# A change to a kernel

A Trainium2 kernel in raw Bass. Each change is traced through the code before it is run; then its result is given, and at the end why.

## The inputs

From the reference program:

~~~python
D_MODEL = 1024
BATCH = 1
SEQ = 256
DEPTH = 2
HEAD_DIM = 64
ROPE_THETA = 500000.0
ROT_DIM = HEAD_DIM // 4
GRID_W = 64
EPS = 1e-6
NEG_INF = -1e30
QBLK = 128
A_HEADS = 3 * D_MODEL // (4 * HEAD_DIM)
A_WIDTH = A_HEADS * HEAD_DIM
A_PATTERNS = ((128, 1), (512, 4), (2048, 16))
B_GROUP_DIM = 64
B_GROUPS = D_MODEL // (4 * B_GROUP_DIM)
B_WIDTH = B_GROUPS * B_GROUP_DIM
B_CHUNK = 128
EVEN_IN = 3 * A_WIDTH + 2 * B_WIDTH
C_HEADS = D_MODEL // (2 * HEAD_DIM)
C_Q_RANK = D_MODEL // 4
C_KV_RANK = D_MODEL // 8
C_NOPE = HEAD_DIM
C_ROPE = HEAD_DIM // 2
C_V = HEAD_DIM
D_HEADS = D_MODEL // (2 * HEAD_DIM)
D_KV_HEADS = 2
D_GROUP = D_HEADS // D_KV_HEADS
D_THETA = 10000.0
ODD_IN = C_Q_RANK + C_KV_RANK + C_ROPE + (D_HEADS + 2 * D_KV_HEADS) * HEAD_DIM
N_EXPERTS = 16
EC_FACTOR = 2
EXPERT_FF = 512
N_Q_HEADS = 8
N_KV_HEADS = 2
GROUP = N_Q_HEADS // N_KV_HEADS
WINDOW = 128
ATTN_BLOCK = WINDOW
Q_WIDTH = N_Q_HEADS * HEAD_DIM
KV_WIDTH = N_KV_HEADS * HEAD_DIM
def setup_inputs(seed=0):
    out = dict(first_inputs(seed))
    for name, value in second_inputs(seed + 1).items():
        if name != "x":
            out[name + "_2"] = value
    return out
def setup_inputs(seed=0):
    import zlib
    import numpy as np
    out = dict(_drawn_inputs(seed))
    spreads = {}
    factors = {'even_gmlp_norm': 2.966,
     'even_b_spatial': 2.881,
     'odd_cq_norm': 8.0,
     'odd_ckv_norm': 8.0,
     'odd_dq_norm': 8.0,
     'odd_dk_norm': 8.0,
     'norm_ffn1_2': 4.677,
     'norm_mix_2': 3.495,
     'norm_ffn2_2': 5.541,
     'attn_sinks_2': 18.126,
     'conv_ln_g_2': 22.343,
     'conv_ln_b_2': 23.126,
     'gate_a_b_2': 51.319,
     'gate_x_b_2': 33.801,
     'norm_final_2': 22.141,
     'conv_b_b_2': 8.0,
     'lru_conv_b_2': 4.944,
     'rel_bias_2': 3.226}
    for name, (base, spread) in spreads.items():
        noise = np.random.default_rng([zlib.crc32(name.encode()), seed]).standard_normal(out[name].shape)
        drawn = base * np.exp(spread * noise) if base else spread * noise
        out[name] = jnp.asarray(drawn.astype(out[name].dtype))
    for name, factor in factors.items():
        out[name] = (out[name] * factor).astype(out[name].dtype)
    return out
~~~

## The kernel

This version passes the check below. Parts that the changes do not touch are left out, as marked.

~~~python
from contextlib import ExitStack
import concourse.bass as bass
import numpy as np
from concourse import mybir
F32 = mybir.dt.float32
F32R = mybir.dt.float32r
ACT = mybir.ActivationFunctionType
ALU = mybir.AluOpType
AX = mybir.AxisListType
P = 128
T = 256
NT = T // P
D = 1024
KD = D // P
# ... lines 15 to 21 left out
FT = FF // P
UNITS = 3 * FT
UNIT = SLOT // 4
NEAR = 64
# ... lines 26 to 47 left out
    at, out = 0, {}
# ... lines 49 to 55 left out
def build(nc, stream, ahead, params, consts, buckets, final_rows, x_in, out):
    ctx = ExitStack()
    with ctx:
        def sb(name, shape, dt=F32):
            return ctx.enter_context(nc.sbuf_tensor(name, shape, dt))
        def sem(name):
            return ctx.enter_context(nc.semaphore(name))
        ring = sb("ring", [P, RING, SLOT])
        x = sb("x", [P, NT, D])
        xn_base = nc.sbuf_base
        xn = sb("xn", [P, NT, D])
        hT_base = nc.sbuf_base
        hT = sb("hT", [P, KD, T])
        cat_base = nc.sbuf_base
        cat = sb("cat", [P, NT, D])
        cat_tail = sb("cat_tail", [P, SLOT // 2])
        par = sb("par", [P, NPARAM])
        con = sb("con", [P, NCONST])
        work_base = nc.sbuf_base
        work = sb("work", [P, 14848])
        stat = sb("stat", [P, 256])
        kept_base = nc.sbuf_base
        kept_slot = sb("kept_slot", [P, SLOT])
        bank = [ctx.enter_context(nc.psum_tensor(f"bank{i}", [P, 512], F32)) for i in range(8)]
        spread = nc.dram_tensor("spread", [8, SPAN], F32)
        def pc(name):
            return par[:, PCOL[name][0]:PCOL[name][1]]
        def cc(name):
            return con[:, CCOL[name][0]:CCOL[name][1]]
        ident, flip = cc("ident"), cc("flip")
        gains = pc("gains").rearrange("p (n k) -> p n k", k=KD)
        W = work
        def region(at, shape):
            n = int(np.prod(shape))
            ap = W[:, at:at + n]
            if len(shape) == 2:
                return ap.rearrange("p (a b) -> p a b", a=shape[0])
            if len(shape) == 3:
                return ap.rearrange("p (a b c) -> p a b c", a=shape[0], b=shape[1])
            return ap
        def part(name, base, at, shape):
            return nc.alloc_sbuf_tensor_at(name, [P] + shape, F32R, offset=base + 4 * at)
        hT_hi = part("hT_hi", hT_base, 0, [KD, T])
# ... lines 99 to 104 stand in the diff
                     for b, (base, at) in enumerate(((kept_base, 0), (kept_base, 2 * UNIT), (work_base, 12352)))]
        rec_left = part("rec_left", work_base, 2048, [KD, T])
        TMP = 14848 - 3072
        PROBS = {"a": region(8704, (3, 2, NT * T)), "c": region(9728, (3, 2, NT * T)), "s": region(TMP, (3, 2, NT * T))}
        PROBS_T = {"a": region(11776, (2, 2 * NT * T)), "s": region(9728, (2, 2 * NT * T)), "c": cat}
        const_in = sem("const_in")
        params_in = sem("params_in")
        x_loaded = [sem("x0_loaded"), sem("x1_loaded")]
        first_in = [sem(f"first{u}_in") for u in range(3)]
        row_power_in = sem("row_power_in")
        slot_in = [sem(f"slot_in{i}") for i in range(RING)]
        slot_used = [sem(f"slot_used{i}") for i in range(RING)]
        x_ready = sem("x_ready")
        x_half = sem("x_half")
        x_part = sem("x_part")
        tail_done = sem("tail_done")
        scatter_part = sem("scatter_part")
        z_done = sem("z_done")
        sq_act, sq_dve = sem("sq_act"), sem("sq_dve")
        power_in = sem("power_in")
        power_out = sem("power_out")
        xn_done = [sem("xn0_done"), sem("xn1_done")]
        turned = sem("turned")
        turn_out = [sem("turn_out_act"), sem("turn_out_dve")]
        turn_src = sem("turn_src")
        proj_done = [sem("proj0_done"), sem("proj1_done")]
        proj_free = [sem("proj0_free"), sem("proj1_free")]
        dve_step = sem("dve_step")
        gelu_done = sem("gelu_done")
        gating_in = sem("gating_in")
        gating_done = sem("gating_done")
        scores_done = sem("scores_done")
        masked_done = sem("masked_done")
        squared = sem("squared")
        heads_out = sem("heads_out")
        probs_done = sem("probs_done")
        probs_turned = sem("probs_turned")
        probsT_done = sem("probsT_done")
        heads_done = sem("heads_done")
        norm_done = sem("norm_done")
        cat_hi, cat_low = sem("cat_hi"), sem("cat_low")
        route_pe, route_act, route_dve = sem("route_pe"), sem("route_act"), sem("route_dve")
        staged = sem("staged")
        ahead_in = [sem(f"ahead_in{i}") for i in range(AHEAD)]
        ahead_used = sem("ahead_used")
        gathered = sem("gathered")
        hcur_out = [sem("hcur_out_act"), sem("hcur_out_dve")]
        expert_gu = sem("expert_gu")
        expert_silu = sem("expert_silu")
        expert_act = sem("expert_act")
        expert_turned = sem("expert_turned")
        expert_actT = sem("expert_actT")
        y_out = [sem("y_out_act"), sem("y_out_dve")]
        scattered = sem("scattered")
        scatter_added = sem("scatter_added")
        turn_hi = sem("turn_hi")
        turn_lo = sem("turn_lo")
        hi_done = sem("hi_done")
        lo_done = sem("lo_done")
# ... lines 164 to 169 stand in the diff
        bucket_in = sem("bucket_in")
        spread_done = sem("spread_done")
        spread_ready = sem("spread_ready")
        spread_out = sem("spread_out")
        rows_in = sem("rows_in")
        rec_in, pad_clear = sem("rec_in"), sem("pad_clear")
        v_turned = sem("v_turned")
        v_out = sem("v_out")
        silu_done = sem("silu_done")
        tap_done = sem("tap_done")
        conv_done = sem("conv_done")
        conv_turned = sem("conv_turned")
        ln_done = sem("ln_done")
        rec_done = sem("rec_done")
        rec_gates = sem("rec_gates")
        rec_act = sem("rec_act")
        rec_dve = sem("rec_dve")
        rec_out = sem("rec_out")
        rec_hi, rec_lo = sem("rec_hi"), sem("rec_lo")
        final_in = sem("final_in")
        stored = sem("stored")
        def ge(eng, s, v):
            if v > 0:
                eng.wait_ge(s, v)
        def slot(n):
            return ring[:, n % RING, :]
        def loaded(eng, n):
            eng.wait_ge(slot_in[n % RING], 16 * (n // RING + 1))
        def used(eng, n):
            eng.wait_ge(slot_used[n % RING], n // RING + 1)
        def release(ins, n):
            ins.then_inc(slot_used[n % RING], 1)
        dve_steps = [0]
        def step(eng, ins):
            ins.then_inc(dve_step, 1)
            dve_steps[0] += 1
            eng.wait_ge(dve_step, dve_steps[0])
        def norm_groups(q):
# ... lines 208 to 244 left out
        uA = region(0, (NT, FF))
        A_Z, A_QK, A_V = 0, 512, 2048
        late = region(13824, (4, T))
# ... lines 248 to 250 left out
        uC = region(0, (NT, 1280))
        upq = region(2560, (NT, 768))
        kc = region(4096, (NT, C_HEADS, C_DIM))
        vC = region(13824, (NT, 512))
        qcT = region(5632, (C_HEADS, T))
        kcT = region(7680, (C_HEADS, T))
# ... lines 257 to 276 left out
        uS = region(0, (NT, 768))
        glu = region(1536, (4, T + KW - 1))
        gluf = W[:, 1536:1536 + 4 * (T + KW - 1)]
        gate_s = region(2680, (2, T))
        qkS = region(3192, (6, T))
        bias_s = region(4728, (S_HEADS, 2 * T))
        vS = region(2680, (NT, P))
        silu_s = region(1536, (4, T))
        conv_s = [cat[:, c // 2, 512 + (c % 2) * T:512 + (c % 2 + 1) * T] for c in range(4)]
        onehot = W[0:32, 8824:8824 + SPAN]
        off_mask = W[0:8, 9336:9336 + SPAN]
        spread_sb = W[0:8, 9848:9848 + SPAN]
        S1_GROUPS = pair_groups([(lambda t, b=b: uS[:, t, b * P:(b + 1) * P], P, qkS[:, b, :]) for b in range(4)]
                                + [(lambda t, b=b: dkkS[:, t, 2 * b:2 * b + 2, :].rearrange("p a b -> p (a b)"), P,
                                    qkS[:, 4 + b, :]) for b in range(2)], backward=(4,))
        gate_r = region(0, (KD, T))
        pad_r = region(2048, (KD, T + LW - 1))
        pad_rf = W[:, 2048:2048 + KD * (T + LW - 1)]
        rec = region(4120, (KD, T))
        dec = region(6168, (KD, T))
        inp = region(8216, (KD, T))
        tnh = region(10264, (KD, T))
        spare = pad_rf[:, 0:2048].rearrange("p (a b) -> p a b", a=KD)
        pick = region(8192, (NT, 512))
        pickg = region(9216, (NT, 512))
        putT = region(10240, (GRP, T))
        hcur = region(11264, (KD, P))
        pcur = region(12288, (T,))
        ybuf = region(12544, (D,))
        scan_a, scan_b, chosen, placed = (W[0:E, 12544 + T * i:12544 + T * (i + 1)] for i in range(4))
        ones = W[0:E, 13568:13568 + T]
        silu_e = region(13568, (2, P))
        act_e = region(13824, (2, P))
        actT_e = region(14080, (2, P))
        pick_g = region(14336, (NT, P))
        aff = region(14592, (NT, E))
        posT = region(14624, (NT, E))
        top8 = W[0:E, 14656:14664]
        ahead_buf = [region(0, (SLOT,)), region(SLOT, (SLOT,)),
                     nc.alloc_sbuf_tensor_at("ahead2", [P, SLOT], F32, offset=xn_base),
# ... lines 317 to 322 stand in the diff
                             ("n3", route_groups(3)), ("n4", norm_groups(4)), ("n5", norm_groups(5)),
                             ("s1", S1_GROUPS), ("cat_s", cat_groups(2)), ("n6", norm_groups(6)),
                             ("n7", norm_groups(7)), ("n8", norm_groups(8)), ("n9", norm_groups(9))):
            TURN_AT[name] = (len(TURNS), len(TURNS) + len(groups))
            TURNS += groups
        SPLIT_TURNS = ("n0", "cat_a", "n2", "n4", "cat_s", "n6", "n7", "n8", "n9")
        TURN_DONE, totals = [], {}
        for name, (first, end) in TURN_AT.items():
            for g in range(first, end):
                signal = turn_lo if name in SPLIT_TURNS else turn_out[g % 2]
                totals[signal.name] = totals.get(signal.name, 0) + 1
                TURN_DONE.append((signal, totals[signal.name]))
        def turn_pe(pe, name, lo=0, hi=None):
            first, end = TURN_AT[name]
            for g in range(first + lo, end if hi is None else first + hi):
                if g >= 4:
                    pe.wait_ge(*TURN_DONE[g - 4])
                for src, at, rows, cols in TURNS[g][0]:
                    out = bank[g % 4][0:rows, at:at + cols]
                    if name == "s1" and g == end - 1:
                        last = nc.tensor.matmul(out, src, flip, start=True, stop=True)
                    else:
                        last = nc.tensor.transpose(out, src, ident)
                last.then_inc(turned, 1)
        def turn_evac(eng, which, name, lo=0, hi=None):
            first, end = TURN_AT[name]
            for g in range(first + lo, end if hi is None else first + hi):
                if g % 2 != which:
                    continue
                eng.wait_ge(turned, g + 1)
                for dst, (rows, at, n), gain in TURNS[g][1]:
                    src = bank[g % 4][0:rows, at:at + n]
                    if which == 0:
                        last = nc.scalar.activation(dst, src, ACT.Copy, scale=1.0 if gain is None else gain)
                    elif gain is None:
                        last = nc.vector.tensor_copy(dst, src)
                    else:
                        last = nc.vector.tensor_scalar(dst, src, gain, None, ALU.mult)
                last.then_inc(turn_out[which], 1)
        CAT_FROM = {"cat_a": 3, "cat_s": 2}
        NEAR_TURNS = ("n4", "n6", "n7", "n8", "n9")
        def near(left, k):
            return left[:, KD - 1 - k, :]
        def split_evac(eng, which, name, j):
            g = TURN_AT[name][0] + j - CAT_FROM.get(name, 0)
            if which == 0:
# ... lines 369 to 372 left out
            for kk in range(2):
                k = 2 * j + kk
                src = bank[g % 4][:, kk * T:(kk + 1) * T]
                if name in NEAR_TURNS:
                    high, low = near(near_hi, k), near(near_lo, k)
                else:
                    high, low = hT_hi[:, k, :], left_lo[:, k, :]
                gain = None if name.startswith("cat") else gains[:, int(name[1:]), k:k + 1]
                if which == 0:
                    last = nc.scalar.activation(high, src, ACT.Copy, scale=1.0 if gain is None else gain)
                elif gain is None:
                    last = nc.vector.tensor_tensor(low, src, high.bitcast(F32), ALU.subtract)
                else:
                    last = nc.vector.scalar_tensor_tensor(low, src, gain, high.bitcast(F32), ALU.mult,
                                                          ALU.subtract)
            last.then_inc(turn_lo if which else turn_hi, 1)
# ... lines 389 to 392 left out
        def gate_unit(f):
            return max(3 * f - 1, 0)
        def up_unit(f):
            return max(3 * f, 1)
        def down_unit(f):
            return min(3 * f + 4, UNITS - 1)
        PASS = 8
        PASS_UNITS = 3 * PASS
# ... lines 401 to 407 left out
        UNIT_BASE, LOW_BASE = {}, {}
        for name in STAGE_UNITS:
            UNIT_BASE[name] = sum(STAGE_UNITS[i] for i in UNIT_BASE)
# ... lines 411 to 415 left out
        def high_buf(name, u):
            if name in ("r_in", "r_out"):
                return rec_units[(u + (16 if name == "r_out" else 0)) % 3][0][:, :]
            return unit_hi[:, (UNIT_BASE[name] + u) % SPLIT, :]
        def low_buf(name, u):
            if name in ("r_in", "r_out"):
                return rec_units[(u + (16 if name == "r_out" else 0)) % 3][1][:, :]
            return unit_lo[:, (UNIT_BASE[name] + u) % SPLIT, :]
        def split_high(act, name, u, it=0):
            n = START[name] + u // 4
            if name == "a_in" and u < 3:
                act.wait_ge(first_in[u], 16)
            elif u % 4 == 0 or (name == "a_in" and u == 3):
                act.wait_ge(slot_in[n % RING], 16 * (n // RING + 1) + 16 * it)
            if u >= depth(name) or name in FOLLOWS_UNITS or name == "r_out":
                act.wait_ge(unit_used, UNIT_BASE[name] + u - depth(name) + 1 + PASS_UNITS * it)
            nc.scalar.activation(high_buf(name, u), raw_unit(name, u), ACT.Copy).then_inc(hi_done, 1)
        def split_low(v, name, u, it=0):
            n = START[name] + u // 4
            v.wait_ge(hi_done, UNIT_BASE[name] + u + 1 + PASS_UNITS * it)
            low = nc.vector.tensor_tensor(low_buf(name, u), raw_unit(name, u), high_buf(name, u).bitcast(F32),
                                          ALU.subtract)
            low.then_inc(slot_used[n % RING] if slot_end(name, u) else lo_done, 1)
        def high_ready(pe, name, u, it=0):
            pe.wait_ge(hi_done, UNIT_BASE[name] + u + 1 + PASS_UNITS * it)
        def low_ready(pe, name, u, it=0):
# ... lines 442 to 444 left out
            else:
                pe.wait_ge(lo_done, LOW_BASE[name] + low_count(name, u) + (PASS_UNITS - RING) * it)
# ... lines 447 to 460 left out
        def up(n, tiles, first, base, stride, width, last):
            return (n, tiles, lambda k: slot(n)[:, base + k * stride:base + k * stride + width],
# ... lines 463 to 472 left out
        stage("c_up", [up(n, 2, 0, 0, 768, 512, False), up(n, 2, 0, 512, 768, 256, False),
                       up(n, 1, 2, 1536, 0, 512, False), up(n, 1, 2, 2048, 0, 512, True)])
# ... lines 475 to 505 left out
        def split_proj_pe(pe, name, after=None, rows_done=None):
# ... lines 507 to 509 left out
            for m in range(first, end):
# ... lines 511 to 514 left out
                if m in LAST_ADDS and name in TAILS and name != "r_out":
                    for t in range(NT):
                        for j in range(4):
                            u = 4 * (m - first) + j
                            high = high_buf(name, u).rearrange("p (k c) -> p k c", k=2)
                            low = low_buf(name, u).rearrange("p (k c) -> p k c", k=2)
                            high_ready(pe, name, u)
                            low_ready(pe, name, u)
                            for kk in range(2):
                                for left, right in ((left_hi, high), (left_lo, high), (left_hi, low)):
                                    mm = nc.tensor.matmul(proj_bank(m, t)[:, 0:width],
                                                          left[:, 2 * j + kk, t * P:(t + 1) * P], right[:, kk, 0:width],
                                                          start=(j == 0 and kk == 0 and right is high and left is left_hi),
                                                          stop=(j == 3 and kk == 1 and right is low),
                                                          skip_group_check=True)
                            if t == 1:
                                mm.then_inc(unit_used, 1)
# ... lines 532 to 536 left out
                for j in range(4):
                    u = 4 * (m - first) + j
                    high = high_buf(name, u).rearrange("p (k c) -> p k c", k=2)
                    low = low_buf(name, u).rearrange("p (k c) -> p k c", k=2)
# ... lines 541 to 543 left out
                    if name == "r_out" and u == 7:
                        low_ready(pe, name, u)
                        for t in range(NT):
                            for kk in range(2):
                                for left, right in ((left_hi, high), (left_lo, high), (left_hi, low)):
                                    mm = nc.tensor.matmul(proj_bank(m, t)[:, 0:width],
                                                          left[:, 2 * j + kk, t * P:(t + 1) * P], right[:, kk, 0:width],
                                                          start=False, stop=(kk == 1 and right is low), skip_group_check=True)
                            mm.then_inc(unit_used if t else tail_done, 1)
                        continue
                    for kk in range(2):
                        for t in range(NT):
                            for left in (left_hi, left_lo):
                                nc.tensor.matmul(proj_bank(m, t)[:, 0:width], left[:, 2 * j + kk, t * P:(t + 1) * P],
                                                 high[:, kk, 0:width], start=(j == 0 and kk == 0 and left is left_hi),
                                                 stop=False, skip_group_check=True)
                    low_ready(pe, name, u)
                    for kk in range(2):
                        for t in range(NT):
                            mm = nc.tensor.matmul(proj_bank(m, t)[:, 0:width], left_hi[:, 2 * j + kk, t * P:(t + 1) * P],
                                                  low[:, kk, 0:width], start=False, stop=(j == 3 and kk == 1),
                                                  skip_group_check=True)
                    mm.then_inc(unit_used, 1)
                    if after is not None:
                        after(m - first, j)
        def split_proj(eng, which, name, dst=None, midway=None, after=None, among=None, evac=None):
            first, end = PROJ_AT[name]
            part_of = split_low if which else split_high
            for j in range(4):
                if j == 2 and midway is not None:
                    midway()
                if j >= TURNED_FROM.get(SPLIT_PROJ[name], 0):
                    if evac is not None:
                        evac(eng, j)
                    elif name not in ("a_out", "s_out"):
                        split_evac(eng, which, SPLIT_PROJ[name], j)
                if j >= EARLY or name not in STAGE_AFTER.values():
                    part_of(eng, name, j)
            for m in range(first, end):
# ... lines 583 to 587 left out
                if dst is not None and dst(m - first) is not None:
                    proj_copy_one(eng, m, which, dst(m - first))
                if after is not None:
                    after(m - first)
        def proj_out(eng, m, t):
            if split_stage(m):
                name, c = split_stage(m)
                eng.wait_ge(unit_used, UNIT_BASE[name] + (6 + 2 * c if name == "s_out" else 4 * c + 4))
# ... lines 596 to 600 left out
        def proj_copy_one(eng, m, t, dst, scalar=None):
# ... lines 602 to 605 left out
            if t == 0 or scalar:
                nc.scalar.activation(dst, src, ACT.Copy).then_inc(proj_free[t], 1)
# ... lines 608 to 674 left out
        def norm_act(act, p, name):
            scratch, stage = W[:, 0:1024] if p == 10 else W[:, 13824:14848], STAGE_AFTER.get(name)
            if stage in EARLY_STAGES:
                for u in range(EARLY):
                    split_high(act, stage, u)
# ... lines 680 to 704 left out
            nc.scalar.activation(xn[:, 0, 0:512], x[:, 0, 0:512], ACT.Copy, scale=stat[:, RS:RS + 1]).then_inc(xn_done[0], 1)
            if late:
                act.wait_ge(*X_SOURCE[p])
                split_high(act, stage, 0)
            act.wait_ge(power_out, POWERS[name + "b"] + 1)
            nc.scalar.activation(xn[:, 1, 512:1024], x[:, 1, 512:1024], ACT.Copy,
                                 scale=stat[:, RS + 1:RS + 2]).then_inc(xn_done[0], 1)
            if late:
                split_high(act, stage, 1)
        SCALED = {q: 2 * i for i, q in enumerate((0, 2, 4, 5, 6, 7, 8, 9))}
        def xn_act(act, at, src=None):
            for half in range(2):
                cols = slice(512 * half, 512 * half + 512)
                nc.scalar.activation(xn[:, 0, cols], (x[:, 0, :] if src is None else src)[:, cols], ACT.Copy,
                                     scale=stat[:, at:at + 1]).then_inc(xn_done[0], 1)
        def xn_dve(v, at, src=None):
# ... lines 721 to 786 left out
        def double_norm_act(act):
# ... lines 788 to 801 left out
            split_high(act, "ffn0", 0)
            act.wait_ge(power_out, POWERS["f0"] + 1)
            xn_act(act, ZR + 2, zs[0])
            split_high(act, "ffn0", 1)
# ... lines 806 to 902 left out
        def weigh_pe(pe, name, i):
            g, heads = PAIR_AT[name] + i, HEADS[name][2 * i:2 * i + 2]
            ge(pe, cat_low, g - 1)
            for s in range(NT):
                for hh in range(2):
# ... lines 908 to 910 left out
                    mm = nc.tensor.matmul(bank[2 + g % 2][64 * hh:64 * hh + 64, 0:T], heads[hh][2](s),
                                          PROBS_T[name][:, g % 2, at:at + T], start=(s == 0), stop=(s == NT - 1),
                                          skip_group_check=True)
# ... lines 914 to 945 left out
        def probsT_act(act, name, i):
            g = PAIR_AT[name] + i
            ge(act, heads_done, g - 1)
            for hh in range(2):
                act.wait_ge(probs_turned, 2 * g + hh + 1)
                nc.scalar.activation(PROBS_T[name][:, g % 2, hh * 512:(hh + 1) * 512], bank[hh][:, :],
                                     ACT.Copy).then_inc(probsT_done, 1)
        def heads_hi_act(act, name, i):
            g = PAIR_AT[name] + i
            act.wait_ge(heads_done, g + 1)
            nc.scalar.activation(hT_hi[:, i, :], bank[2 + g % 2][:, 0:T], ACT.Copy).then_inc(cat_hi, 1)
# ... lines 957 to 1223 left out
        def c_mix_act(act):
            def squares(c):
                n = 512 if c == 1 else P
                for t in range(NT):
# ... lines 1228 to 1230 left out
                    if c == 2:
                        last = nc.scalar.activation(uC[:, t, 1152:1280], src[:, P:2 * P], ACT.Copy)
# ... lines 1233 to 1291 left out
        def moe_pe(pe, l, n0):
# ... lines 1293 to 1324 left out
            def group(g, first):
                seen = 4 * l + g
                later = 0 if first else 32 * (g - 1)
                for e in range(GRP):
# ... lines 1329 to 1341 left out
                    for half, n in enumerate((na, nb)):
# ... lines 1343 to 1345 left out
                        for kk in range(4):
                            for j in range(4):
                                mm = nc.tensor.matmul(bank[4 + e % 2][32 * j:32 * j + 32, 0:256],
# ... lines 1349 to 1351 left out
                                                      skip_group_check=True)
# ... lines 1353 to 1363 left out
                    for j in range(4):
                        for i in range(4):
                            mm = nc.tensor.matmul(bank[7][32 * i:32 * i + 32, 0:256],
                                                  actT_e[:, e % 2, j * CAP:(j + 1) * CAP],
                                                  w[:, j, i * 256:(i + 1) * 256], start=(j == 0), stop=(j == 3),
                                                  skip_group_check=True)
# ... lines 1370 to 1379 left out
                for i in range(4):
                    t, half = reversed(divmod(i, 2)) if l else divmod(i, 2)
                    mm = nc.tensor.matmul(bank[2 * t + half][:, :], pcur[:, t * P:(t + 1) * P],
                                          ybuf[:, half * 512:(half + 1) * 512], start=first, stop=True,
                                          skip_group_check=True)
# ... lines 1385 to 1390 left out
        def hcur_act(act, l, q, g=0):
            act.wait_ge(gathered, 8 * l + 1 + 2 * g)
            for k in range(4):
                last = nc.scalar.activation(hcur[:, k, :], bank[4][:, k * P:(k + 1) * P], ACT.Copy,
                                            scale=gains[:, q, k:k + 1])
            last.then_inc(hcur_out[0], 1)
        def moe_act(act, l, n0):
# ... lines 1398 to 1405 left out
            def others():
                act.wait_ge(route_pe, s + 4)
                nc.scalar.activation(pcur, bank[0][:, 0:T], ACT.Copy)
                nc.scalar.activation(putT[:, 1, :], bank[0][:, T:2 * T], ACT.Copy).then_inc(route_act, 1)
            def group(g, first):
                seen = 4 * l + g
                for e in range(GRP):
                    nd = moe_slots(n0, e, first)[2]
                    act.wait_ge(expert_gu, 4 * seen + e + 1)
                    nc.scalar.activation(silu_e[:, e % 2, :], bank[4 + e % 2][:, 0:P], ACT.Silu).then_inc(expert_silu, 1)
# ... lines 1416 to 1421 left out
                    for i in range(2):
                        last = nc.scalar.activation(ybuf[32 * e:32 * e + 32, i * 256:(i + 1) * 256],
                                                    bank[7][32 * i:32 * i + 32, 0:256], ACT.Copy)
# ... lines 1425 to 1427 left out
                    if first and e == 2 and l == 1:
                        act.dma_start(W[:, 0:D], bass.AP(tensor=final_rows.tensor, offset=0, ap=[[0, P], [1, D]]))\
# ... lines 1430 to 1497 left out
                    nc.vector.tensor_tensor(act_e[:, e % 2, :], silu_e[:, e % 2, :], bank[4 + e % 2][:, P:2 * P],
                                            ALU.mult).then_inc(expert_act, 1)
                    v.wait_ge(expert_turned, 4 * seen + e + 1)
                    nc.vector.tensor_copy(actT_e[:, e % 2, :], bank[6][:, 0:P]).then_inc(expert_actT, 1)
                    if e == 0:
                        v.wait_ge(scattered, seen + 1)
                    if nd is None:
                        v.wait_ge(ahead_used, AHEAD * l + HELD.index((e, 2)) + 1)
                    else:
                        v.wait_ge(slot_used[nd % RING], nd // RING + 1 + (0 if first else 2 * (g - 1)))
                    for i in range(2, 4):
                        last = nc.vector.tensor_copy(ybuf[32 * e:32 * e + 32, i * 256:(i + 1) * 256],
                                                     bank[7][32 * i:32 * i + 32, 0:256])
                    last.then_inc(y_out[1], 1)
                    if first and e == 1:
                        others()
            group(0, True)
            with v.Fori(1, E // GRP) as g:
                hcur_dve(v, l, q, g)
                group(g, False)
            for i in range(4):
                t, cols = HALVES[i] if l else ROWS[i]
                if i == 3:
                    v.wait_ge(scattered, 4 * l + 5)
                else:
                    v.wait_ge(scatter_part, 12 * l + 10 + i)
                xs = x[:, t, cols]
                nc.vector.tensor_tensor(xs, bank[2 * t + cols.start // 512][:, :], xs,
                                        ALU.add).then_inc(scatter_added if i == 3 else x_part, 1)
                if l == 1:
                    weighted_part(v, i)
        def moe_pool(pool, l):
            pool.wait_ge(route_act, 2 * l + 2)
            pool.wait_ge(route_dve, 6 * l + 6)
            with pool.Fori(1, E // GRP) as g:
                pool.wait_ge(scattered, 4 * l + g + 1)
                for t in range(NT):
                    nc.gpsimd.tensor_copy(pick_g[:, t, :], W[:, bass.ds(g * P + 8192 + 512 * t, P)])
# ... lines 1536 to 1563 stand in the diff
                high_ready(pe, name, u, it)
                pe.wait_ge(ffn_act, base + f + 1 + PASS * it)
                if f == FT - 1:
                    low_ready(pe, name, u, it)
                    for i in range(4):
                        t, half = divmod(i, 2)
                        for left, right in ((act_hi, high), (act_lo, high), (act_hi, low)):
                            mm = nc.tensor.matmul(bank[2 * t + half][:, :], left[:, f % 2, t * P:(t + 1) * P],
                                                  right[:, half * 512:(half + 1) * 512], start=False,
                                                  stop=(right is low), skip_group_check=True)
                        mm.then_inc(unit_used if i == 3 else tail_done, 1)
                    return
                for j in range(4):
                    t, half = j // 2, j % 2
                    for left in (act_hi, act_lo):
                        nc.tensor.matmul(bank[j][:, :], left[:, f % 2, t * P:(t + 1) * P],
                                         high[:, half * 512:(half + 1) * 512],
                                         start=(f == 0 and left is act_hi), stop=False, skip_group_check=True)
                low_ready(pe, name, u, it)
                for j in range(4):
                    t, half = j // 2, j % 2
                    mm = nc.tensor.matmul(bank[j][:, :], act_hi[:, f % 2, t * P:(t + 1) * P],
                                          low[:, half * 512:(half + 1) * 512], start=False,
                                          stop=False, skip_group_check=True)
                mm.then_inc(unit_used, 1)
            gate_up(0)
            gate_up(1)
            down(0)
            with pe.Fori(0, 2) as it:
                for f in range(2, 2 + PASS):
                    gate_up(f, it)
                    down(f - 1, it)
            for f in range(2 + 2 * PASS, FT):
                gate_up(f)
                down(f - 1)
            down(FT - 1)
        def ffn_act_engine(act, i):
            base, name = FT * i, f"ffn{i}"
            def tile(f, it=0):
# ... lines 1603 to 1613 stand in the diff
            tile(1)
            with act.Fori(0, 2) as it:
                for f in range(2, 2 + PASS):
                    tile(f, it)
            for f in range(2 + 2 * PASS, FT):
                tile(f)
        def ffn_dve(v, i):
            base, name = FT * i, f"ffn{i}"
            def tile(f, it=0):
# ... lines 1623 to 1633 stand in the diff
                nc.vector.tensor_tensor(act_lo[:, f % 2, :], act_f[:, f % 2, :], act_hi[:, f % 2, :].bitcast(F32),
                                        ALU.subtract).then_inc(ffn_act, 1)
            for j in range(4):
                split_evac(v, 1, FFN_TURNS[name], j)
            tile(0)
            tile(1)
            with v.Fori(0, 2) as it:
                for f in range(2, 2 + PASS):
                    tile(f, it)
            for f in range(2 + 2 * PASS, FT):
                tile(f)
            if NEXT_FFN.get(name):
                ahead_low(v, NEXT_FFN[name])
            if name == "ffn0":
                v.wait_ge(x_ready, 3)
            for i in range(4):
                t, cols = ROWS[i]
                if i == 3:
                    v.wait_ge(unit_used, UNIT_BASE[name] + UNITS)
                else:
                    v.wait_ge(tail_done, TAIL_AT[name] + i)
                xs = x[:, t, cols]
                nc.vector.scalar_tensor_tensor(xs, bank[i][:, :], 0.5, xs, ALU.mult,
                                               ALU.add).then_inc(x_ready if i == 3 else x_part, 1)
        conv_bank = [bank[0], bank[1]]
        convw = pc("convw").rearrange("p (c j) -> p c j", c=4)
        OPS = [(c, j) for c in range(4) for j in range(KW + 1)]
        odd_s = kept_slot[:, 0:4 * T].rearrange("p (c t) -> p c t", c=4)
        def s_mix_pe(pe):
            n0 = START["s_in"]
            places = [(n0, 0, P), (n0, 2 * P, 3 * P), (n0 + 1, 0, P), (n0 + 1, 2 * P, 3 * P)]
            for c, (n, av, ag) in enumerate(places):
                if c % 2 == 0:
                    loaded(pe, n)
                w = slot(n).rearrange("p (k c) -> p k c", k=KD)
                for at, col in ((0, av), (T, ag)):
                    for k in range(KD):
                        if c == 0 and at == 0 and k % 2 == 0:
# ... lines 1672 to 1701 left out
            for u, (c, j) in enumerate(MIXED_UNITS):
                high = high_buf("s_out", u).rearrange("p (k c) -> p k c", k=2)
                low = low_buf("s_out", u).rearrange("p (k c) -> p k c", k=2)
# ... lines 1705 to 1713 left out
                if (c, j) == MIXED_UNITS[-1]:
                    low_ready(pe, "s_out", u)
                    for t in range(NT):
                        for kk in range(2):
                            for left, right in ((hT_hi, high), (cat_lo, high), (hT_hi, low)):
                                mm = nc.tensor.matmul(proj_bank(first + c, t)[:, :], left[:, 2 * j + kk, t * P:(t + 1) * P],
                                                      right[:, kk, :], start=False, stop=(kk == 1 and right is low),
                                                      skip_group_check=True)
                        mm.then_inc(unit_used if t else tail_done, 1)
                    break
                for kk in range(2):
                    for t in range(NT):
                        for left in (hT_hi, cat_lo):
                            nc.tensor.matmul(proj_bank(first + c, t)[:, :], left[:, 2 * j + kk, t * P:(t + 1) * P],
                                             high[:, kk, :], start=(j == 0 and kk == 0 and left is hT_hi), stop=False,
                                             skip_group_check=True)
                low_ready(pe, "s_out", u)
                for kk in range(2):
                    for t in range(NT):
                        mm = nc.tensor.matmul(proj_bank(first + c, t)[:, :], hT_hi[:, 2 * j + kk, t * P:(t + 1) * P],
                                              low[:, kk, :], start=False, stop=(j == 3 and kk == 1), skip_group_check=True)
                mm.then_inc(unit_used, 1)
        def s_mix_act(act):
# ... lines 1737 to 1749 left out
            for t in range(NT):
                src = bass.AP(tensor=spread, offset=1 + P * t, ap=[[1, P], [SPAN, S_HEADS], [1, T]])
# ... lines 1752 to 1758 left out
            nc.scalar.activation(vS[:, :, :].rearrange("p a b -> p (a b)"), bank[7][:, 0:T], ACT.Copy).then_inc(v_out, 1)
            turn_evac(act, 0, "s1")
            attend_act(act, "s")
            def conv_silu():
                for j in (2, 3):
                    g = TURN_AT["cat_s"][0] + j - 2
                    act.wait_ge(turned, g + 1)
                    for kk in range(2):
                        c = 2 * j - 4 + kk
                        last = nc.scalar.activation(silu_s[:, c, :], bank[g % 4][:, kk * T:(kk + 1) * T], ACT.Silu,
                                                    bias=pc("lnb")[:, c:c + 1], scale=pc("lng")[:, c:c + 1])
                    last.then_inc(silu_done, 1)
                for j in (2, 3):
                    act.wait_ge(silu_done, j - 1)
                    nc.scalar.activation(hT_hi[:, 2 * j:2 * j + 2, :], silu_s[:, 2 * j - 4:2 * j - 2, :],
                                         ACT.Copy).then_inc(turn_hi, 1)
            for u in range(4):
                split_high(act, "s_out", u)
            conv_silu()
            for u in range(4, 8):
                split_high(act, "s_out", u)
# ... lines 1780 to 1859 left out
        def r_mix_pe(pe):
            turns = TURN_AT["n8"][0]
            def halves(g):
                for i in range(2):
                    u, out = 2 * g + i, bank[(g + 4) % 8][:, i * T:(i + 1) * T]
                    high = high_buf("r_in", u).rearrange("p (k c) -> p k c", k=KD)
                    low = low_buf("r_in", u).rearrange("p (k c) -> p k c", k=KD)
                    high_ready(pe, "r_in", u)
                    for k in range(KD):
                        if u == 0 and k % 2 == 0:
                            pe.wait_ge(*TURN_DONE[turns + k // 2])
                        nc.tensor.matmul(out, high[:, k, :], near(near_hi, k), start=(k == 0), stop=False)
                        nc.tensor.matmul(out, high[:, k, :], near(near_lo, k), start=False, stop=False)
                    low_ready(pe, "r_in", u)
                    for k in range(KD):
                        mm = nc.tensor.matmul(out, low[:, k, :], near(near_hi, k), start=False, stop=(k == KD - 1))
                    mm.then_inc(unit_used, 1)
# ... lines 1877 to 1897 left out
        def r_mix_act(act):
            for j in range(4):
                split_evac(act, 0, "n8", j)
            split_high(act, "r_in", 2)
# ... lines 1902 to 1905 left out
            split_high(act, "r_in", 3)
            act.wait_ge(pad_clear, 1)
            for g in range(4):
                act.wait_ge(unit_used, UNIT_BASE["r_in"] + 2 * g + 2)
                nc.scalar.activation(pad_r[:, 2 * g:2 * g + 2, LW - 1:], bank[4 + g][:, :].rearrange("p (a b) -> p a b", a=2),
                                     ACT.Copy).then_inc(rec_in, 1)
                split_high(act, "r_in", 2 * g + 4)
                if g < 3:
                    split_high(act, "r_in", 2 * g + 5)
        def r_gelu_act(act, g):
            act.wait_ge(unit_used, UNIT_BASE["r_in"] + 2 * g + 10)
            nc.scalar.activation(gate_r[:, 2 * g:2 * g + 2, :].rearrange("p a b -> p (a b)"), bank[g][:, :],
                                 ACT.Gelu_apprx_tanh).then_inc(wide_act, 1)
        def r_gates_act(act):
# ... lines 1920 to 1929 left out
            split_high(act, "r_in", 11)
            act.wait_ge(rec_act, 11)
            nc.scalar.activation(dec, dec, ACT.Exp).then_inc(rec_act, 1)
            split_high(act, "r_in", 12)
            act.wait_ge(rec_act, 12)
            nc.scalar.activation(spare, dec, ACT.Square).then_inc(rec_act, 1)
            split_high(act, "r_in", 13)
            act.wait_ge(rec_dve, 4)
            nc.scalar.activation(tnh, tnh, ACT.Sqrt, scale=-1.0).then_inc(rec_act, 1)
            for u in (14, 15):
                split_high(act, "r_in", u)
            for g in range(3):
                r_gelu_act(act, g)
            for u in range(2):
                split_high(act, "r_out", u)
            r_gelu_act(act, 3)
            split_high(act, "r_out", 2)
            for j in range(4):
                act.wait_ge(rec_out, j + 1)
                nc.scalar.activation(rec_left[:, 2 * j:2 * j + 2, :], tnh[:, 2 * j:2 * j + 2, :], ACT.Copy).then_inc(rec_hi, 1)
            for u in range(3, 8):
                split_high(act, "r_out", u)
        def r_mix_dve(v):
# ... lines 1953 to 1975 left out
            base = len(OPS) - 1
            for g in range(4):
                split_low(v, "r_in", 2 * g + 3)
                v.wait_ge(rec_in, g + 1)
                for i in range(2 * LW):
# ... lines 1981 to 1985 left out
                    else:
                        v.wait_ge(tap_done, base + 2 * (LW - 1) * g + i - 1)
# ... lines 1988 to 2088 left out
        def _(act):
# ... lines 2090 to 2118 left out
            act.dma_start(W[:, 0:D], bass.AP(tensor=final_rows.tensor, offset=D, ap=[[0, P], [1, D]]))\
# ... lines 2120 to 2241 left out
        w, at = s[n].reshape(P, KD, 512), 0
# ... lines 2243 to 2320 left out
~~~

## The check

Each version is built for the chip and then run in the instruction-level simulator with its race detector on. The run must end, and the outputs must be finite and agree with the reference within bounds. A version can fail by a data race, a semaphore race, a deadlock, NaN or inf, wrong values, a read of memory that it has not written, or a refusal by the build. The simulator fills memory that was never written with NaN and refuses most reads of bytes that still belong to an earlier tile.

## Change 1, to the kernel above

~~~diff
--- before.py
+++ after.py
@@ -99,6 +99,7 @@
         norm_lo, cat_lo = part("norm_lo", cat_base, 0, [KD, T]), part("cat_lo", xn_base, 0, [KD, T])
         near_hi = nc.alloc_sbuf_tensor_at("near_hi", [P, KD, T], F32R, offset=hT_base - NEAR)
         near_lo = nc.alloc_sbuf_tensor_at("near_lo", [P, KD, T], F32R, offset=cat_base - NEAR)
+        near_both = nc.alloc_sbuf_tensor_at("near_both", [P, 2, KD, T], F32R, offset=hT_base - NEAR)
         act_hi, act_lo = part("act_hi", work_base, 3072, [2, T]), part("act_lo", work_base, 3584, [2, T])
         unit_hi, unit_lo = part("unit_hi", work_base, 5632, [SPLIT, UNIT]), part("unit_lo", work_base, 9728, [SPLIT, UNIT])
         rec_units = [[part(f"rec_unit{b}_{i}", base, at + i * UNIT, [UNIT]) for i in range(2)]
@@ -164,6 +165,8 @@
         unit_used = sem("unit_used")
         ffn_product = sem("ffn_product")
         ffn_silu = sem("ffn_silu")
+        ffn_half = sem("ffn_half")
+        ffn_sum = sem("ffn_sum")
         ffn_act = sem("ffn_act")
         wide_done = sem("wide_done")
         wide_act, wide_dve = sem("wide_act"), sem("wide_dve")
@@ -317,6 +320,7 @@
                      nc.alloc_sbuf_tensor_at("ahead3", [P, SLOT], F32, offset=cat_base), kept_slot]
         silu_f = region(2048, (2, T))
         act_f = region(2560, (2, T))
+        sum_f = region(5120, (2, T))
         TURNS, TURN_AT = [], {}
         for name, groups in (("n0", norm_groups(0)), ("a", A_GROUPS), ("cat_a", gated_group()), ("n1", route_groups(1)),
                              ("n2", norm_groups(2)), ("c1", C1_GROUPS), ("c2", C2_GROUPS), ("c3", C3_GROUPS),
@@ -1536,28 +1540,31 @@
                 nc.gpsimd.tensor_copy(pcur, W[:, bass.ds(g * T + 10240, T)]).then_inc(staged, 1)
         NEXT_FFN = {"ffn1": "ffn2", "ffn2": "r_in"}
         FFN_TURNS = {"ffn0": "n4", "ffn1": "n6", "ffn2": "n7", "ffn3": "n9"}
+        def hidden_bank(f, which):
+            return bank[4 + 2 * (f % 2) + which]
         def ffn_pe(pe, i):
             base, name = FT * i, f"ffn{i}"
             turns = TURN_AT[FFN_TURNS[name]][0]
-            def hidden(f, u, at, it):
-                out = bank[4 + f % 4][:, at:at + T]
+            def hidden(f, u, which, it):
+                out = hidden_bank(f, which)
                 high = high_buf(name, u).rearrange("p (k c) -> p k c", k=KD)
                 low = low_buf(name, u).rearrange("p (k c) -> p k c", k=KD)
                 high_ready(pe, name, u, it)
                 for k in range(KD):
                     if u == 0 and k % 2 == 0:
                         pe.wait_ge(*TURN_DONE[turns + k // 2])
-                    nc.tensor.matmul(out, high[:, k, :], near(near_hi, k), start=(k == 0), stop=False)
-                    nc.tensor.matmul(out, high[:, k, :], near(near_lo, k), start=False, stop=False)
+                    nc.tensor.matmul(out[:, :], high[:, k, :], near_both[:, :, KD - 1 - k, :], start=(k == 0), stop=False,
+                                     skip_group_check=True)
                 low_ready(pe, name, u, it)
                 for k in range(KD):
-                    mm = nc.tensor.matmul(out, low[:, k, :], near(near_hi, k), start=False, stop=(k == KD - 1))
+                    mm = nc.tensor.matmul(out[:, 0:T], low[:, k, :], near(near_hi, k), start=False, stop=(k == KD - 1),
+                                          skip_group_check=True)
                 mm.then_inc(unit_used, 1)
             def gate_up(f, it=0):
-                if f >= 4:
-                    pe.wait_ge(ffn_act, base + f - 3 + PASS * it)
+                if f >= 2:
+                    pe.wait_ge(ffn_act, base + f - 1 + PASS * it)
                 hidden(f, gate_unit(f), 0, it)
-                hidden(f, up_unit(f), T, it)
+                hidden(f, up_unit(f), 1, it)
             def down(f, it=0):
                 u = down_unit(f)
                 high, low = high_buf(name, u), low_buf(name, u)
@@ -1603,11 +1610,17 @@
                 if f + 1 < FT:
                     split_high(act, name, gate_unit(f + 1), it)
                     split_high(act, name, up_unit(f + 1), it)
-                split_high(act, name, down_unit(f), it)
-                act.wait_ge(unit_used, UNIT_BASE[name] + up_unit(f) + 1 + PASS_UNITS * it)
                 if f >= 2:
                     act.wait_ge(ffn_act, base + f - 1 + PASS * it)
-                nc.scalar.activation(silu_f[:, f % 2, :], bank[4 + f % 4][:, 0:T], ACT.Silu).then_inc(ffn_silu, 1)
+                def lower_half(which, u):
+                    act.wait_ge(unit_used, UNIT_BASE[name] + u + 1 + PASS_UNITS * it)
+                    nc.scalar.activation(sum_f[:, f % 2, :], hidden_bank(f, which)[:, T:2 * T], ACT.Copy).then_inc(ffn_half, 1)
+                lower_half(0, gate_unit(f))
+                split_high(act, name, down_unit(f), it)
+                act.wait_ge(ffn_sum, 2 * (base + f) + 1 + 2 * PASS * it)
+                nc.scalar.activation(silu_f[:, f % 2, :], sum_f[:, f % 2, :], ACT.Silu).then_inc(ffn_silu, 1)
+                act.wait_ge(ffn_silu, base + f + 1 + PASS * it)
+                lower_half(1, up_unit(f))
             for j in range(4):
                 split_evac(act, 0, FFN_TURNS[name], j)
             tile(0)
@@ -1623,11 +1636,18 @@
                 if f + 1 < FT:
                     split_low(v, name, gate_unit(f + 1), it)
                     split_low(v, name, up_unit(f + 1), it)
+                total = sum_f[:, f % 2, :]
+                def add_halves(which):
+                    v.wait_ge(ffn_half, 2 * (base + f) + 1 + which + 2 * PASS * it)
+                    nc.vector.tensor_tensor(total, hidden_bank(f, which)[:, 0:T], total, ALU.add).then_inc(ffn_sum, 1)
+                add_halves(0)
                 split_low(v, name, down_unit(f), it)
                 v.wait_ge(ffn_silu, base + f + 1 + PASS * it)
+                add_halves(1)
                 if f >= 2:
                     v.wait_ge(unit_used, UNIT_BASE[name] + down_unit(f - 2) + 1 + PASS_UNITS * it)
-                up = bank[4 + f % 4][:, T:2 * T]
+                v.wait_ge(ffn_sum, 2 * (base + f + 1) + 2 * PASS * it)
+                up = total
                 nc.vector.tensor_tensor(act_f[:, f % 2, :], silu_f[:, f % 2, :], up, ALU.mult).then_inc(ffn_product, 1)
                 nc.vector.tensor_tensor(act_hi[:, f % 2, :], silu_f[:, f % 2, :], up, ALU.mult).then_inc(ffn_product, 1)
                 v.wait_ge(ffn_product, 2 * (base + f + 1) + 2 * PASS * it)
~~~

### Trace

**1. Hunks in order.**
- `near_both`: an F32R view `[P, 2, KD, T]` at `hT_base - NEAR`, over `near_hi` and the 8192 bytes after it.
- Semaphores `ffn_half` and `ffn_sum` are added.
- `sum_f = region(5120, (2, T))`: work columns 5120 to 5632.
- `hidden_bank(f, which)`: bank 4+2*(f%2)+which. `hidden` now makes 512-wide products into a whole bank, then a 256-wide low product. `gate_up` waits from f=2 instead of f=4.
- ACT tile: copies the upper half of each bank to `sum_f`, applies Silu to `sum_f`, and moves the down split later.
- DVE tile: adds the lower half in place in `sum_f`, and `up` becomes `sum_f`.

**2. Does `near_both[:, 1]` name the bytes of `near_lo`?** `hT` is 8 x 256 x 4 = 8192 bytes per partition, and `cat_base` is read directly after it. `near_hi` sits at `hT_base - 64` and `near_lo` at `cat_base - 64`, so they are 8192 apart. Index 1 of `near_both` steps KD*T*4 = 8192, the same distance. Index `KD - 1 - k` is exactly what `near` returns. The bytes match.

**3. Are both halves written before PE reads them?** For u=0 and even k, PE waits `TURN_DONE[turns + k // 2]`. The FFN turns n4, n6, n7 and n9 are all in `SPLIT_TURNS`, so that signal is `turn_lo`. DVE raises it after computing low from `high.bitcast(F32)`, so the high half is finished too; its wait on `turn_hi` is in left-out lines. PE formerly read both halves behind the same signal.

**4. Operand legality.** The moving operand is `[P, 2, 256]`, 512 elements in two runs, with partitions in dim 0. The Trainium skill gives 128x512 as the moving limit for all dtypes, and one output as at most one 2 KiB bank; 512 fp32 fills it exactly. F32R at width 512 is already used in `down`. The output is 2-D and the moving operand 3-D with the same count; whether the builder compares ranks is not printed, so this stays a small residual risk.

**5. Accumulation bits.** k=0 has `start=True` over 512 columns, so the whole bank is overwritten and its bits set. k=1..7 add. The low matmuls with `start=False` add to columns 0:256. The result is hi*hi + lo*hi in the lower half and hi*left_lo in the upper: the same three products as before. Columns 256:512 never see `stop=True`; the skill says `last_mm` has no effect on hardware, and `skip_group_check=True` is given. Gate and up no longer share a bank, so no second start clears anything live.

**6. Bank reuse.** f=0 uses banks 4 and 5, f=1 uses 6 and 7, f=2 uses 4 and 5 again. At f=2 PE waits `ffn_act >= base+1`, which is tile 0 complete. At f=9, it=1: base+8+8 = base+16, so sixteen tiles, through tile 15, are done; the global tile is 17, and 17-2 = 15. At f=21: base+20, tile 19. PASS=8 is even, so f%2 agrees across trips. `down` holds banks 0 to 3 and the turns use `g % 4`, so they are disjoint.

Are banks 5 to 7 now entered earlier than older readers leave? The first FFN product needs the first norm turn, whose `xn` is scaled by a whole-row statistic. That needs the residual adds which drain earlier projection banks. `down(FT - 1)` waits for the last `ffn_act`, which covers the FFN's own readers of banks 4 to 7.

**7. PSUM collisions inside a tile.** ACT reads bank (f,0) upper after `unit_used` passes the gate unit; PE is then in bank (f,1) or beyond. DVE reads bank (f,0) lower only after `ffn_half` 2(base+f)+1, raised by that ACT read's completion. ACT then reads bank (f,1) after the up unit, and DVE reads it after `ffn_half` 2(base+f)+2. The two engines never hold the same bank together, and PE returns only after `ffn_act`.

**8. Hazards on `sum_f`.** For f=0:
- ACT writes, `ffn_half`=1.
- DVE adds in place, `ffn_sum`=1.
- ACT waits 1, Silu, `ffn_silu`=1.
- ACT waits that Silu's own completion, then writes the upper half of up, `ffn_half`=2.
- DVE adds, `ffn_sum`=2, and waits 2 before reading `up`.

Tile f=2 rewrites slot 0 after `ffn_act >= base+1`; `act_lo` is issued behind the wait on `ffn_product`, which covers both reads of `up`. In loops the offsets are 2*PASS*it for the two-per-tile semaphores and PASS*it for `ffn_silu`; f=2, it=1 gives 2*base+4+1+16, which is tile 10. Each semaphore has one incrementing engine, so no mixture meets a wait.

**9. Is work column 5120 to 5632 free?** `silu_f`, `act_f`, `act_hi` and `act_lo` end at 4096; `unit_hi` starts at 5632. Earlier owners include `ahead_buf[1]`, `bias_s` and `rec`. ACT's first write follows the FFN's first unit on PE, itself behind the norm of the earlier stage's result, so those readers are done. A use hidden in left-out lines cannot be excluded, though neither r_in early buffer (both in the kept slot) lies there.

**10. Deadlock.** The suspicion is the down split, now behind `lower_half(0)`. Units are gate 3f-1, up 3f, down 3f+4. Taking `unit_hi`'s 4096 columns as four units, split 3f+2 needs unit 3f-2 = `down(f-2)`, 3f+3 needs gate(f), and 3f+4 needs up(f). PE reaches gate(f) and up(f) from splits of tile f-1 and `ffn_act` of tile f-2. DVE's first add needs only ACT's first copy, which precedes the down split; DVE's down split follows and waits ACT's. Silu needs the first add, and the second copy needs only Silu and up(f). PE `down(f-1)` waits tile f-1's `ffn_act`. At f=21 the units are 62, 63 and 65, with 64 from tile 20. No cycle, and the low-split order that releases ring slots is unchanged.

**11. Removed wait.** ACT's wait on the up unit now lives in `lower_half(1, up_unit(f))`. DVE's up-bank read is ordered through `ffn_half`. `silu_f` reuse keeps its `ffn_act` wait, and `act_hi` keeps the `down_unit(f - 2)` wait.

**12. Weighing.** No fault followed from the printed lines. The riskiest access is the second copy overwriting `sum_f` while Silu might still read it; `act.wait_ge(ffn_silu, base + f + 1 + PASS * it)` closes that. Remaining doubt is a builder check on the mixed-rank matmul or on the missing stop. The forecast is a pass.

Verdict before the run: it passes the check (chance of passing: 83 in 100).

### Result

The version read memory that it had not written, or went out of bounds.

~~~text
RuntimeError: Attempt to read data for sbuf tensor near_both_54 (id: 22) accessed memory that's potentially conflicting with
  - near_hi_52 (line 100, 
~~~

## Trying a fix

The message refuses a read through `near_both_54` (id 22) because its bytes conflict with `near_hi_52`, placed at line 100; the list is cut after that entry. `split_evac` writes the norm turns n4, n6, n7 and n9 through `near_hi` and `near_lo`, two separate tensors. `hidden` now reads those bytes through a third tensor, `near_both`, which nothing writes. The addresses agree: `hT_base - NEAR`, and 8192 bytes later `cat_base - NEAR`. The waits agree too, but the bytes still belong to the tensors that wrote them. The added `near_both` allocation with its read in `hidden` sets this off. A repair needs one owner for writes and reads. Making both old names slices of `near_both` does that at the declaration, covers every user including `r_mix_pe`, and keeps the wide product. `sum_f` needs no such cure: it is written and read through `work`.

~~~diff
--- before.py
+++ after.py
@@ -98,7 +98,6 @@
         hT_hi = part("hT_hi", hT_base, 0, [KD, T])
         norm_lo, cat_lo = part("norm_lo", cat_base, 0, [KD, T]), part("cat_lo", xn_base, 0, [KD, T])
-        near_hi = nc.alloc_sbuf_tensor_at("near_hi", [P, KD, T], F32R, offset=hT_base - NEAR)
-        near_lo = nc.alloc_sbuf_tensor_at("near_lo", [P, KD, T], F32R, offset=cat_base - NEAR)
         near_both = nc.alloc_sbuf_tensor_at("near_both", [P, 2, KD, T], F32R, offset=hT_base - NEAR)
+        near_hi, near_lo = near_both[:, 0, :, :], near_both[:, 1, :, :]
         act_hi, act_lo = part("act_hi", work_base, 3072, [2, T]), part("act_lo", work_base, 3584, [2, T])
         unit_hi, unit_lo = part("unit_hi", work_base, 5632, [SPLIT, UNIT]), part("unit_lo", work_base, 9728, [SPLIT, UNIT])
~~~

Every printed write and read of the two halves now goes through `near_both`, at unchanged addresses and behind unchanged waits, so the ownership conflict should end. No space or semaphore count changes. The slices support the printed indexing and `bitcast`; a left-out use that needs a tensor handle is a small risk. The larger one is a hidden second fault: the 512-wide product of mixed rank, or a left-out owner of the `sum_f` columns. A pass is more likely than not. Chance of passing: 82 in 100.

The patched version passed the check.

The run confirms that one owner for writes and reads ends the refusal, and that the 512-wide mixed-rank product and the `sum_f` columns pass; the patched version was not run on a chip. The patch only quiets the check: the program uses the same bytes behind the same waits. It gives up neither an overlap nor a part of the change.

## Why change 1 failed

The rule comes from the stated check: the simulator refuses most reads of bytes that still belong to an earlier tile, and it goes by the tensor that wrote them, not by the address. Before the change PE read each half as `near(near_hi, k)` or `near(near_lo, k)`, the names that `split_evac` writes.

On a chip the addresses are plain bytes and coincide, and PE waits `TURN_DONE[turns + k // 2]`, a `turn_lo` that DVE raises after reading `high` and writing `low`. From the code, only the checker objects.

The trace in hindsight. Step 2 asked whether `near_both[:, 1]` names the bytes of `near_lo` and closed with "The bytes match." Step 3 then asked only when those bytes are written. Neither asked under which tensor name, and step 3's "PE formerly read both halves behind the same signal" hid that the name had changed.

The printed code showed it: three `alloc_sbuf_tensor_at` calls over shared bytes, `high, low = near(near_hi, k), near(near_lo, k)` as the writes, and a first matmul on `near_both`. With the check's stated refusal, that decides the case at the first FFN product.

So the false step is step 12's "No fault followed from the printed lines." It ranked the `sum_f` overwrite as the riskiest access and left the doubt on matmul rank and the missing stop; the patched version keeps all three and passes. Steps 2 and 3 hold on addresses and waits. Step 9's list of earlier owners is short, without effect here: `kc = region(4096, (NT, C_HEADS, C_DIM))` also covers columns 5120 to 5632 if `C_DIM` is `C_NOPE + C_ROPE` = 96.

To carry over. When a change adds another `alloc_sbuf_tensor_at` over bytes that already have a name, matching addresses and waits are not enough for this simulator: check that the bytes are written through the tensor that reads them, or that both are views of one allocation.
